# A change to a kernel

A Trainium2 kernel in raw Bass. Each change is traced through the code before it is run; then its result is given, and at the end why.

## The inputs

From the reference program:

~~~python
D_MODEL = 2048
BATCH = 1
SEQ = 1024
DEPTH = 1
DEC_BATCH = 8
DEC_SEQ = 4
PAST_LEN = 512
PAGE_SIZE = 128
D_MIX = D_MODEL
D_ATT = D_MIX // 2
D_SSM = D_MIX // 4
D_MEM = D_MIX - D_ATT - D_SSM
HEAD_DIM = 128
N_HEADS = D_ATT // HEAD_DIM
N_KV_HEADS = 2
GQA = N_HEADS // N_KV_HEADS
N_IDX_HEADS = 16
IDX_DIM = 64
MAX_TOPK = 256
Q_BLOCK = 128
SSM_GROUP = 16
N_SSM_GROUPS = D_SSM // SSM_GROUP
SSM_STATE = 64
N_MEM = 256
N_MEM_HEADS = 4
MEM_HEAD_DIM = D_MEM // N_MEM_HEADS
EPS = 1e-6
SPLITS = (D_ATT, N_KV_HEADS * HEAD_DIM, N_KV_HEADS * HEAD_DIM, D_ATT, N_IDX_HEADS * IDX_DIM, IDX_DIM, N_IDX_HEADS, D_SSM, D_SSM, D_MEM, D_MEM)
D_IN = D_ATT * 2 + N_KV_HEADS * HEAD_DIM * 2 + N_IDX_HEADS * IDX_DIM + IDX_DIM + N_IDX_HEADS + D_SSM * 2 + D_MEM * 2
kernel_name = 'hymba_dsa_s5_memory_decoder_step'
~~~

The reference program's inputs, by name, type and shape:

~~~text
x_prompt: float32 [1, 1024, 2048]
x_sample: float32 [8, 4, 2048]
mem_prompt: float32 [1, 256, 2048]
cache_k: float32 [1, 40, 128, 2, 128]
cache_v: float32 [1, 40, 128, 2, 128]
cache_kidx: float32 [1, 40, 128, 64]
cache_mem_k: float32 [1, 8, 256, 4, 128]
cache_mem_v: float32 [1, 8, 256, 4, 128]
state_ssm_re: float32 [1, 8, 32, 64]
state_ssm_im: float32 [1, 8, 32, 64]
page_table: int32 [8, 4]
g_norm: float32 [1, 2048]
w_in: float32 [1, 2048, 5712]
g_mem: float32 [1, 2048]
w_mem_kv: float32 [1, 2048, 1024]
lam_re: float32 [1, 32, 64]
lam_im: float32 [1, 32, 64]
log_dt: float32 [1, 32]
b_re: float32 [1, 32, 64, 16]
b_im: float32 [1, 32, 64, 16]
c_re: float32 [1, 32, 16, 64]
c_im: float32 [1, 32, 16, 64]
d_skip: float32 [1, 32, 16]
w_glu: float32 [1, 512, 1024]
w_out: float32 [1, 2048, 2048]
g_final: float32 [2048]
~~~

## The kernel

This version passes the check below. Parts that the changes do not touch are left out, as marked.

~~~python
import math
from contextlib import ExitStack
import numpy as np
import concourse.bass as bass
from concourse import mybir
F32 = mybir.dt.float32
F16 = mybir.dt.float16
BF16 = mybir.dt.bfloat16
I32 = mybir.dt.int32
ALU = mybir.AluOpType
ACT = mybir.ActivationFunctionType
AX_X = mybir.AxisListType.X
P = 128
D_MODEL, SEQ, DEC_BATCH, DEC_SEQ, PAST_LEN, PAGE = 2048, 1024, 8, 4, 512, 128
HEAD_DIM, N_HEADS, N_KV, GQA = 128, 8, 2, 4
N_IDX, IDX_DIM = 16, 64
GROUPS, GROUP, STATE = 32, 16, 64
N_MEM, N_MEM_HEADS = 256, 4
D_SSM = D_MEM = 512
EPS = 1e-6
TOPK = min(256, SEQ // 4)
TOPK_S = min(256, (PAST_LEN + DEC_SEQ) // 4)
KT = D_MODEL // P
NS = DEC_BATCH * DEC_SEQ
TOK = SEQ + NS
QT = SEQ // P
PIECES = [(TOK // 3 * n, TOK // 3) for n in range(3)]
THIRDS = [(0, 384), (384, 384), (768, 256 + NS)]
LATE = (TOK - TOPK) // 2
LATE_PIECES = [(TOPK + LATE * n, LATE) for n in range(2)]
QI_CHUNKS = range(1, 9)
OFF_Q, OFF_K, OFF_V, OFF_GA = 0, 1024, 1280, 1536
OFF_QI, OFF_KI, OFF_U, OFF_GS, OFF_QM, OFF_GM = 2560, 3584, 3664, 4176, 4688, 5200
KIWI = IDX_DIM + N_IDX
SLAB = 256
CHUNK = 128
ROOT_H = 256.0
W_SHIFT = 2.0 ** -14
M_SHIFT = 2.0 ** -15
TINY = 1e-30
SPAN = 8
BLKS = SEQ // SPAN
BATCHES = 4
KEPT = [OFF_Q + SLAB * s for s in range(6)] + [OFF_QM, OFF_QM + SLAB]
GATE = [OFF_GA + SLAB * s for s in range(4)] + [OFF_GS, OFF_GS + SLAB, OFF_GM, OFF_GM + SLAB]
LOOP_SLABS = [c for s in range(0, 8, 2) for c in (KEPT[s], GATE[s], KEPT[s + 1], GATE[s + 1])]
def stored(col):
    for n, c in enumerate(LOOP_SLABS):
        if c <= col < c + SLAB:
            return 2 * n + (col - c) // P
    raise ValueError(col)
_pieces = [OFF_QI + SLAB * s for s in range(4)] + [OFF_U + SLAB * s for s in range(2)] + LOOP_SLABS
CHUNKS = [(OFF_KI, KIWI)] + [(c + d, CHUNK) for c in _pieces for d in (0, CHUNK)]
FIRST_U, FIRST_Z = 9, 13
START, PERIOD = 16, 7
# ... lines 56 to 62 stand in the diff
FIRST_S = 19
N_S = (len(CHUNKS) - FIRST_S) // 2
H1, H2 = PIECES[1][0], PIECES[2][0]
WIDTH = TOK // 3
OPERANDS = ("a11", "s2", "s3", "s1", "a12", "s4", "a21", "a22")
GROUPS_DONE = ("P1", "R1a", "P6", "P7", "P5", "R1b", "P2", "P3", "R2a", "R2b", "P4")
LAST_USE = dict(a11="R1a", s2="P6", s3="P7", s1="P5", a12="P2", s4="P3", a21="R2a", a22="P4")
ACT_READS = ("E1", "E6", "H", "R1", "C12", "R2")
DVE_READS = ("C22", "C11", "C21")
SUMS = ("s3", "s2", "s1", "s4")
SCALED = ("a11", "a21", "a22", "a12")
QUARTERS = ("a11", "a12", "a21", "a22")
SLOPES = [2.0 ** (-8.0 * (h + 1) / N_HEADS) for h in range(N_HEADS)]
WIDE = 4 * (2 * D_SSM + TOK)
def glu_rooms(wide):
    return (wide[:, 0:8 * D_SSM].rearrange("p (k n) -> p k n", k=4),
            wide[:, 8 * D_SSM:8 * D_SSM + 4 * TOK].rearrange("p (k n) -> p k n", k=4))
def last_stores(b):
    return 16 * (1 + (len(CHUNKS) - FIRST_U) // 2)
def load_chunk(eng, io, wb, w_loaded, c):
    col, w = CHUNKS[c]
    src = io["w_in"][0].rearrange("(k p) n -> p k n", p=P)[:, :, col:col + w]
    eng.dma_start(wb[:, c % 2, :, 0:w], src).then_inc(w_loaded[c % 2], 16)
TILES = 16
KEYS_BEFORE = [0, 0, 64, 64, 64, 64, 64, 16]
VALUES_BEFORE = 16
PER = TILES // BATCHES
POW = SPAN + 1
INVALID, PAD, REPLACED, CUT, FAR = -2e38, -2.2e38, -3e38, -2.5e38, -1e30
IDX_TILES = list(range(TOPK // P, QT))
IDX_OFF = {t: P * sum(x + 1 for x in IDX_TILES if x < t) for t in IDX_TILES}
IDX_COLS = P * sum(x + 1 for x in IDX_TILES)
ROUNDS = TOPK // 8
RANKS = IDX_TILES[::-1]
TWO_PI = 2 * np.pi
PI_A = 6.28125
PI_B = float(np.float32(np.round((TWO_PI - PI_A) * 2**20) / 2**20))
PI_C = float(np.float32(TWO_PI - PI_A - PI_B))
MAGIC = 1.5 * 2**23
PI_IN = float(np.nextafter(np.float32(np.pi), np.float32(0)))
class Link:
    def __init__(self, eng, sem, base=0):
        self.eng, self.sem, self.base, self.n = eng, sem, base, 0
    def on(self, eng):
        self.eng = eng
        return self
    def __call__(self, ins):
        ins.then_inc(self.sem, 1)
        self.n += 1
        self.eng.wait_ge(self.sem, self.base + self.n)
        return ins
def build_program(nc, io):
    top = ExitStack()
    def sb_in(ctx, name, shape, dt=F32):
        return ctx.enter_context(nc.sbuf_tensor(name, shape, dt))
    def sem(name):
        return top.enter_context(nc.semaphore(name))
    with top:
        dve_chain, pool_chain = Link(None, sem("dve_chain")), Link(None, sem("pool_chain"))
        ps = top.enter_context(nc.psum_tensor("ps", [P, 8, 512], F32))
        z_dram = nc.dram_tensor("z_scratch", (len(LOOP_SLABS) * 2, P, TOK), F32, kind="Internal").ap()
        u_dram = nc.dram_tensor("u_scratch", (D_SSM, TOK), F32, kind="Internal").ap()
        r_dram = nc.dram_tensor("inv_scratch", (N_KV * QT, P, GQA), F32, kind="Internal").ap()
        y_dram = nc.dram_tensor("y_scratch", (D_SSM, TOK), F32, kind="Internal").ap()
        s_dram = nc.dram_tensor("score_scratch", (P, IDX_COLS), F32, kind="Internal").ap()
        k_dram = nc.dram_tensor("kern_scratch", (GROUPS, GROUP, SPAN * GROUP), F32, kind="Internal").ap()
        ident = sb_in(top, "ident", [P, P])
        wis = sb_in(top, "wis", [P, QT + 1, N_IDX])
        cmin = sb_in(top, "cmin", [P, P])
        score = sb_in(top, "score", [P, IDX_COLS])
        ones = sb_in(top, "ones", [P, P])
        qi_s = sb_in(top, "qi_s", [P, N_IDX // 2, NS])
        k_room = sb_in(top, "k_room", [P, D_MODEL])
        wide = sb_in(top, "wide", [P, WIDE])
        ki_s = sb_in(top, "ki_s", [P, 2, NS])
        mid = ExitStack()
        with mid:
            h16 = sb_in(mid, "h16", [P, 2, KT, TOK], F16)
            h_unit = sb_in(mid, "h_unit", [P, 1])
            par = sb_in(mid, "par", [P, 5, TILES])
# ... lines 143 to 161 left out
            z_stored, glu_loaded = [sem(f"z_stored{b}") for b in range(2)], sem("glu_loaded")
# ... lines 163 to 166 left out
        with late:
            y_room = sb_in(late, "y_room", [P, (QT + 1) * D_MODEL])
            mixT = y_room[:, 0:KT * TOK].rearrange("p (k n) -> p k n", k=KT)
# ... lines 170 to 173 left out
            with ExitStack() as heads:
                kT = sb_in(heads, "kT", [P, N_KV, TOK])
# ... lines 176 to 188 left out
                with ExitStack() as by_token:
                    kv_tok = sb_in(by_token, "kv_tok", [P, QT + 1, 2 * N_KV * HEAD_DIM])
                    v_or_q = sb_in(by_token, "v_or_q", [P, N_KV * TOK])
# ... lines 192 to 459 left out
def block_b(nc, io, v, sem, sb_in):
# ... lines 461 to 466 left out
    with own:
# ... lines 468 to 508 left out
        zst = sb("zst", [P, 2, TOK])
        m8 = sb("m8", [P, 8])
        t_room = sb("t_room", [P, 15 * WIDTH])
        kw_f = t_room[:, 0:TOK]
# ... lines 513 to 541 left out
        z_stored, glu_loaded = v["z_stored"], v["glu_loaded"]
# ... lines 543 to 617 left out
        def _(sp):
            def load_u(t):
# ... lines 620 to 623 left out
                sp.wait_ge(z_stored[t % 2], 16 * (stores(FIRST_U + t) + 1))
# ... lines 625 to 629 left out
                src = rows[:, SEQ:TOK].rearrange("(g c) (q b) -> q c g b", c=GROUP, q=DEC_SEQ)
# ... lines 631 to 686 left out
            for i in range(N_S):
# ... lines 688 to 709 left out
                if i in STORE_RANKED:
                    n = STORE_RANKED[i]
# ... lines 712 to 723 left out
            for n in range(len(STORE_RANKED), len(RANKS)):
# ... lines 725 to 909 left out
        def _(act):
# ... lines 911 to 956 left out
            def evac_u(c, n, sub):
# ... lines 958 to 961 left out
                if n == 2:
                    outs.append((zst[:, sub, SEQ:TOK].rearrange("p (q b) -> p b q", q=DEC_SEQ), every,
                                 lambda src: src[:, w - NS:w].rearrange("p (b q) -> p b q", q=DEC_SEQ)))
                evac(c, n, outs)
            def evac_z(c, n, sub):
# ... lines 967 to 969 left out
                elif c in HEAD_OF:
# ... lines 971 to 973 left out
                    if n == 2:
                        last = nc.scalar.activation(zst[:, sub, SEQ:TOK], ps[:, n, w - NS:w], ACT.Copy, scale=unit[:, c % 4, 2:3])
# ... lines 976 to 1021 left out
            def evac_slab(i, name):
# ... lines 1023 to 1030 left out
                if c in HEAD_OF:
                    last = nc.scalar.activation(zst[:, sub, t0:t0 + w_p], ps[:, bank, 0:w_p], ACT.Copy, scale=u[sub][:, 3:4])
                    if w_p < w:
                        last = nc.scalar.activation(zst[:, sub, SEQ:TOK], ps[:, bank, w_p:w], ACT.Copy, scale=u[0][:, 2:3])
# ... lines 1035 to 1047 left out
            def store_slab(i, sub):
# ... lines 1049 to 1053 left out
                act.dma_start(z_dram[c - FIRST_Z], zst[:, sub, :]).then_inc(z_stored[sub], 16)
# ... lines 1055 to 1071 left out
            for c in QI_CHUNKS:
# ... lines 1073 to 1076 left out
                if c == 4:
                    act.wait_ge(kw_read, KW_READS)
                    act.dma_start(io["out_kidx_p"][0, 0].rearrange("(t p) d -> p t d", p=P), ki_out[:, 0:QT, :]).then_inc(z_stored[0], 16)
                    act.dma_start(io["out_kidx_s"][0].rearrange("b s d -> (b s) d"), ki_out[0:NS, QT, :]).then_inc(z_stored[1], 16)
# ... lines 1081 to 1122 left out
            for c in range(FIRST_U, FIRST_S):
# ... lines 1124 to 1133 left out
                act.wait_ge(z_stored[sub], 16 * stores(c))
# ... lines 1135 to 1161 left out
                act.dma_start(dst, zst[:, sub, :]).then_inc(z_stored[sub], 16)
            for i in range(N_S):
# ... lines 1164 to 1170 left out
                act.wait_ge(z_stored[0], 16 * stores(c))
# ... lines 1172 to 1177 left out
                act.wait_ge(z_stored[1], 16 * stores(c + 1))
# ... lines 1179 to 1219 left out
        def _(pool):
            link = v["pool_chain"].on(pool)
            TT = nc.gpsimd.tensor_tensor
            def make_sums(k):
# ... lines 1224 to 1229 left out
                TT(mine[:, 0:2 * WIDTH], h16[:, 0, k, H1:TOK], h16[:, 1, k, H1:TOK], ALU.add)
                link(TT(z, h16[:, 0, LATE_K + k, H2:TOK], h16[:, 1, LATE_K + k, H2:TOK], ALU.add))
# ... lines 1232 to 1270 left out
        def _(dve):
# ... lines 1272 to 1625 left out
            def low_last(k):
                dve.wait_ge(t_high, t_high_0 + LATE_K + k + 1)
                TT(h16[:, 1, k, H2:TOK], sums_a[:, k % 3 * WIDTH:(k % 3 + 1) * WIDTH], h16[:, 0, k, H2:TOK],
# ... lines 1629 to 1642 left out
            def combine(i, name):
# ... lines 1644 to 1653 left out
                if w_p < w:
                    z = zst[:, sub, SEQ:TOK]
                    last = STT(out=z, in0=ps[:, bank, w_p:w], scalar=u[0][:, 2:3], in1=z, op0=ALU.mult, op1=ALU.add)
                last.then_inc(added, 1)
            first_tile_alone = True
            for c in range(SUMS_AT, FIRST_S - 1):
                set_unit(c + 1)
                states_work.append(of_states(c))
                background(MADE_US if c == SUMS_AT else 12)
                low_sums(2 * (c - SUMS_AT))
                background(5)
                low_sums(2 * (c - SUMS_AT) + 1)
                background(3)
            states_work.append(of_states(FIRST_S - 1))
            background(3.5)
            low_sums(LATE_K - 2)
            background(3)
            set_slab_unit(0)
            low_sums(LATE_K - 1)
            for k in range(3):
                make_last(k)
            background(4)
            for i in range(N_S):
                c = FIRST_S + 2 * i
                first_tile_alone = False
                if i:
                    combine(i - 1, "C21")
                states_work.append(of_states(c))
                if i:
                    background(BACK[0])
                else:
                    background(9, ranking=False)
                    for k in range(6):
                        low_last(k)
                        if k + 3 < LATE_K:
                            make_last(k + 3)
                        if k == 2:
                            background(1, ranking=False)
                combine(i, "C22")
                states_work.append(of_states(c + 1))
                if i:
                    background(BACK[1])
                else:
                    background(1.5, ranking=False)
                    for k in range(6, LATE_K):
                        low_last(k)
                combine(i, "C11")
                background(BACK[2])
                if i + 1 < N_S:
                    set_slab_unit(i + 1)
                background(BACK[3])
            combine(N_S - 1, "C21")
            background(1000)
def block_c(nc, io, v, sem, sb_in):
    ident, ps, z_dram, y_dram, mixT, kT, kv_tok = (v[n] for n in ("ident", "ps", "z_dram", "y_dram", "mixT", "kT", "kv_tok"))
    own = ExitStack()
    with own:
        sb = lambda name, shape: sb_in(own, name, shape)
        w_glu, yT = glu_rooms(v["wide"])
        vT = v["v_or_q"][:].rearrange("p (g n) -> p g n", g=N_KV)
        q_t, kmq, q_loaded = v["v_or_q"], v["kmq"], v["q_loaded"]
        qmT = sb("qmT", [P, 4, TOK])
        sg = sb("sg", [P, 2, 384])
        ag = sb("ag", [P, 384])
        mem_kv = sb("mem_kv", [P, 2, 2, D_MEM])
        mkT_flat = v["y_room"][:, KT * TOK:KT * TOK + 4 * N_MEM]
        mkT = mkT_flat.rearrange("p (h n) -> p h n", h=4)
        pm = v["k_room"][:].rearrange("p (b h n) -> p b h n", b=2, h=4)
        pmT = mem_kv[:, 0, :, :].rearrange("p k (h n) -> p k h n", h=4)
        nmx = sb("nmx_c", [P, QT, 4])
        nb = sb("nb_c", [P, QT, 4])
        rs = sb("rs_c", [P, QT, 4])
        rinv = sb("rinv_c", [P, QT, 4])
        glu_loaded, z_stored = v["glu_loaded"], v["z_stored"]
        kv_loaded, mem_loaded, gate_s_loaded, gate_m_loaded, gate_a_loaded = (
            sem(n) for n in ("kv_loaded", "mem_loaded", "gate_s_loaded", "gate_m_loaded", "gate_a_loaded"))
        glu_mm, glu_sig, glu_used = sem("glu_mm"), sem("glu_sig"), sem("glu_used")
        kv_turned, kv_copied, kv_stored = sem("kv_turned"), sem("kv_copied"), v["kv_stored"]
        mk_turned, mk_copied = sem("mk_turned"), sem("mk_copied")
        s_mm, nb_ready, exp_done, p_ready = sem("s_mm_c"), sem("nb_ready_c"), sem("exp_done_c"), sem("p_ready_c")
        p_turned, p_copied = sem("p_turned_c"), [sem(f"p_copied_c{k}") for k in range(2)]
        o_mm, o_used = sem("o_mm_c"), sem("o_used_c")
# ... lines 1736 to 1741 stand in the diff
            return 0 if i == 1 else 2
        def pair(col):
            return z_dram[stored(col):stored(col) + 2].rearrange("c p n -> p c n")
# ... lines 1745 to 1763 stand in the diff
            sp.wait_ge(gate_a_loaded, 64)
            sp.wait_ge(kv_copied, QT + 1)
            for t in range(2):
                load_queries(sp, queries(q_t), z_dram, t, q_loaded)
            for n, name in enumerate(("out_k", "out_v")):
                part = slice(n * 256, n * 256 + 256)
                dst = io[name + "_p"][0, 0].rearrange("(t p) h d -> p t (h d)", p=P)
                sp.dma_start(dst, kv_tok[:, 0:QT, part]).then_inc(kv_stored, 16)
                dst = io[name + "_s"][0].rearrange("b s h d -> (b s) (h d)")
                sp.dma_start(dst, kv_tok[0:NS, QT, part]).then_inc(kv_stored, 16)
            sp.wait_ge(kv_stored, kv_stored_0 + 64)
            sp.wait_ge(score_back, score_back_0 + 16)
        @block.gpsimd
        def _(pool):
            link = v["pool_chain"].on(pool)
            link(nc.gpsimd.iota(kmq[:], pattern=[[1, SEQ]], base=-(SEQ - P), channel_multiplier=-1,
                                allow_small_or_imprecise_dtypes=True))
            link(nc.gpsimd.affine_select(out=kmq[:], in_=kmq[:], compare_op=ALU.is_ge, fill=FAR, base=SEQ - P,
                                         pattern=[[-1, SEQ]], channel_multiplier=1))
            pool.wait_ge(kv_turned, QT + 1)
            for g in range(N_KV):
                link(nc.gpsimd.tensor_scalar(kT[:, g, 0:SEQ], kT[:, g, 0:SEQ], SCALE, None, ALU.mult))
        @block.tensor
        def _(pe):
            def glu(i):
                c, n = GLU[i]
                t0, w = THIRDS[n]
                if i >= 2:
                    pe.wait_ge(glu_used, i)
                for a in range(2):
                    for k in range(4):
                        last = nc.tensor.matmul(ps[:, glu_bank(i) + a, 0:w], w_glu[:, k, a * D_SSM + c * P:a * D_SSM + (c + 1) * P],
                                                yT[:, k, t0:t0 + w], start=(k == 0), stop=(k == 3))
                last.then_inc(glu_mm, 1)
# ... lines 1798 to 1803 stand in the diff
                last.then_inc(s_mm, 1)
            def turn(u):
                pe.wait_ge(p_ready, u + 1)
                for k in range(2):
                    if u >= 1:
                        pe.wait_ge(p_copied[k], u)
                    for h in range(N_MEM_HEADS):
                        last = nc.tensor.transpose(ps[:, 4 + k, h * P:(h + 1) * P], pm[:, u % 2, h, k * P:(k + 1) * P], ident[:])
                    last.then_inc(p_turned, 1)
            def values(u):
                for k in range(2):
                    pe.wait_ge(p_copied[k], u + 1)
                if u >= 2:
                    pe.wait_ge(o_used, u - 1)
                for h in range(N_MEM_HEADS):
                    for k in range(2):
                        last = nc.tensor.matmul(ps[:, 6 + u % 2, h * P:(h + 1) * P], mem_kv[:, 1, k, h * P:(h + 1) * P],
                                                pmT[:, k, h, :], start=(k == 0), stop=(k == 1))
                last.then_inc(o_mm, 1)
            pe.wait_ge(glu_loaded, 32)
            glu(0)
            glu(1)
            pe.wait_ge(kv_loaded, 32)
            for t in range(QT + 1):
                n = P if t < QT else NS
                if t >= 2:
                    pe.wait_ge(kv_copied, t - 1)
                for a, src in enumerate((kT, kT, vT, vT)):
                    last = nc.tensor.transpose(ps[0:n, 4 + t % 2, a * P:(a + 1) * P], src[:, a % 2, t * P:t * P + n], ident[:])
                last.then_inc(kv_turned, 1)
            glu(2)
            pe.wait_ge(mem_loaded, 64)
            for h in range(N_MEM_HEADS):
                for k in range(2):
                    last = nc.tensor.transpose(ps[:, 6 + h // 2, (2 * (h % 2) + k) * P:(2 * (h % 2) + k + 1) * P],
                                               mem_kv[:, 0, k, h * P:(h + 1) * P], ident[:])
            last.then_inc(mk_turned, 1)
            pe.wait_ge(mk_copied, 1)
            pe.wait_ge(kv_copied, QT + 1)
            for s in range(QT + 1):
                if s < QT:
                    logits(s)
                if s:
                    turn(s - 1)
                glu(GLU_FIRST + s)
                if s:
                    values(s - 1)
        @block.scalar
        def _(act):
            def gate(i):
                w = THIRDS[GLU[i][1]][1]
                act.wait_ge(glu_mm, i + 1)
                if i >= 2:
                    act.wait_ge(glu_used, i - 1)
                nc.scalar.activation(sg[:, i % 2, 0:w], ps[:, glu_bank(i) + 1, 0:w], ACT.Sigmoid).then_inc(glu_sig, 1)
            gate(0)
            gate(1)
            for t in range(QT + 1):
                n = P if t < QT else NS
                act.wait_ge(kv_turned, t + 1)
                nc.scalar.activation(kv_tok[0:n, t, :], ps[0:n, 4 + t % 2, :], ACT.Copy).then_inc(kv_copied, 1)
            gate(2)
            act.wait_ge(mk_turned, 1)
            nc.scalar.activation(mkT_flat, ps[:, 6:8, :].rearrange("p a n -> p (a n)"), ACT.Copy).then_inc(mk_copied, 1)
            for s in range(QT + 1):
                if s >= 1:
                    u = s - 1
                    act.wait_ge(p_turned, 2 * u + 1)
                    if u:
                        act.wait_ge(o_mm, u)
                    nc.scalar.activation(pmT[:, 0, :, :].rearrange("p h n -> p (h n)"), ps[:, 4, :], ACT.Copy).then_inc(p_copied[0], 1)
                if s < QT:
                    act.wait_ge(nb_ready, s + 1)
                    if s >= 2:
                        act.wait_ge(p_turned, 2 * (s - 1))
                    for h in range(N_MEM_HEADS):
                        nc.scalar.activation(pm[:, s % 2, h, :], ps[:, h // 2, (h % 2) * N_MEM:(h % 2 + 1) * N_MEM],
                                             ACT.Exp, bias=nb[:, s, h:h + 1], scale=SCALE, accum_out=rs[:, s, h:h + 1]).then_inc(exp_done, 1)
                gate(GLU_FIRST + s)
        @block.vector
        def _(dve):
            link = v["dve_chain"].on(dve)
            TSC, TT = nc.vector.tensor_scalar, nc.vector.tensor_tensor
            def multiply(i):
# ... lines 1888 to 1893 stand in the diff
                o = mixT[:, 8 + c, 0:SEQ].rearrange("p (k j) -> p j k", j=SPAN)[:, t0 // BLKS:(t0 + w_p) // BLKS, :]
                x = ag[:, 0:w_p].rearrange("p (j k) -> p j k", k=BLKS)
                last = TT(o, o, x, ALU.mult)
                if w_p < w:
                    o = mixT[:, 8 + c, SEQ:TOK].rearrange("p (b q) -> p q b", q=DEC_SEQ)
# ... lines 1899 to 1908 stand in the diff
                    src = ps[:, 0:2, :].rearrange("p a (h n) -> p (a h) n", h=2)
                    link(nc.vector.tensor_reduce(nmx[:, s, :], src, AX_X, ALU.max, negate=True))
                    TSC(nb[:, s, :], nmx[:, s, :], SCALE, None, ALU.mult).then_inc(nb_ready, 1)
                if s >= 1:
                    u = s - 1
                    dve.wait_ge(p_turned, 2 * u + 2)
                    if u:
                        dve.wait_ge(o_mm, u)
                    nc.vector.tensor_copy(pmT[:, 1, :, :].rearrange("p h n -> p (h n)"), ps[:, 5, :]).then_inc(p_copied[1], 1)
                if s < QT:
                    dve.wait_ge(exp_done, 4 * (s + 1))
                    link(nc.vector.reciprocal(rinv[:, s, :], rs[:, s, :]))
                    TT(pm[:, s % 2, :, :], pm[:, s % 2, :, :], rinv[:, s, :].unsqueeze(2).to_broadcast([P, 4, N_MEM]),
                       ALU.mult).then_inc(p_ready, 1)
                multiply(GLU_FIRST + s)
# ... lines 1924 to 1929 stand in the diff
    return room[:, 0:2 * N_HEADS * P].rearrange("p (b h n) -> p b h n", b=2, h=N_HEADS)
def load_queries(eng, q_t, z_dram, t, q_loaded):
    for s in range(N_HEADS // 2):
        at = stored(OFF_Q + SLAB * s)
        src = z_dram[at:at + 2, :, t * P:(t + 1) * P].rearrange("c p n -> p c n")
        eng.dma_start(q_t[:, t % 2, 2 * s:2 * s + 2, :], src).then_inc(q_loaded[t % 2], 16)
def block_d(nc, io, v, sem, sb_in):
    ident, ps, z_dram, mixT, kT, kv_tok, score = (v[n] for n in ("ident", "ps", "z_dram", "mixT", "kT", "kv_tok", "score"))
    own = ExitStack()
    with own:
        sb = lambda name, shape: sb_in(own, name, shape)
        kmq, q_loaded = v["kmq"], v["q_loaded"]
        dist = sb("dist", [P, 3, SEQ])
        q_t = queries(v["v_or_q"])
        lg = sb("lg", [P, 2, SEQ])
        pr = v["wide"][:, 0:2 * GQA * SEQ].rearrange("p (a h n) -> p a h n", a=2, h=GQA)
        prT = sb("prT", [P, 2, GQA, P])
        HEADS = QT * N_HEADS
        nmx = sb("nmx_d", [P, HEADS])
        rs = sb("rs_d", [P, HEADS])
        rinv = sb("rinv_d", [P, HEADS])
        spread_inv = sb("spread_inv", [P, 2, GQA * P])
        r_dram = v["r_dram"]
        dist_ready = sem("dist_ready")
        s_mm, s_read = sem("s_mm_d"), sem("s_read_d")
        exp_done, rinv_ready = sem("exp_done_d"), sem("rinv_ready_d")
        rinv_written, rinv_spread, mix_scaled = sem("rinv_written"), sem("rinv_spread"), sem("mix_scaled")
        p_turned, p_copied = sem("p_turned_d"), [sem(f"p_copied_d{k}") for k in range(2)]
        o_mm, o_used = sem("o_mm_d"), sem("o_used_d")
        UNITS = [(t, g) for t in range(QT) for g in range(N_KV)]
        first_key_block = [sum(t + 1 for t, _ in UNITS[:u]) for u in range(len(UNITS) + 1)]
        STEPS = len(UNITS) + 2
        def blocks(u, j):
            if not 0 <= u < len(UNITS):
                return []
            kb = UNITS[u][0] + 1
            return [(u, k) for k in range(kb * j // GQA, kb * (j + 1) // GQA)]
        def turned_at(s, j):
            return blocks(s - 1, j)
        def valued_at(s, j):
            return turned_at(s, j - 1) if j else turned_at(s - 1, GQA - 1)
        block = own.enter_context(nc.Block(name="attend"))
        @block.sync
        def _(sp):
            sp.dma_start(v["pages"][:], io["page_table"].rearrange("b n -> (b n)").unsqueeze(0)).then_inc(v["pages_loaded"], 16)
            sp.dma_start(v["wi_dram"], v["wis"][0:NS, QT, :]).then_inc(v["wi_moved"], 16)
            sp.wait_ge(v["wi_moved"], 16)
            src = v["wi_dram"].rearrange("t h -> (t h)").rearrange("(p b r a) -> b a r p", b=2, r=NS, a=2)
            for b2 in range(2):
                for a in range(2):
                    m = 2 * b2 + a
                    sp.dma_start(v["wi_col"][NS * m:NS * (m + 1), :], src[b2, a], allow_slow_non_contiguous=True).then_inc(v["wi_moved"], 16)
            sp.wait_ge(v["pages_loaded"], 16)
            for u, (t, g) in enumerate(UNITS):
                if g == 0 and 1 <= t < QT - 1:
                    sp.wait_ge(s_mm, N_HEADS * t)
                    load_queries(sp, q_t, z_dram, t + 1, q_loaded)
                if 4 <= u < 4 + DEC_BATCH:
                    load_index_keys(sp, io, v, u - 4)
                if u == 12:
                    sp.wait_ge(dist_ready, len(IDX_TILES))
                if 12 <= u < 14:
                    load_keys(sp, io, v, u - 12, keys_room(score, 2048 * (u - 12)))
                sp.wait_ge(rinv_ready, u + 1)
                sp.dma_start(r_dram[u], rinv[:, GQA * u:GQA * (u + 1)]).then_inc(rinv_written, 16)
                sp.wait_ge(rinv_written, 16 * (u + 1))
                if u >= 2:
                    sp.wait_ge(mix_scaled, u - 1)
                sp.dma_start(spread_inv[:, u % 2, :], r_dram[u].rearrange("p j -> (p j)").partition_broadcast(P)).then_inc(rinv_spread, 16)
        @block.gpsimd
        def _(pool):
            link = v["pool_chain"].on(pool)
            def prepare(t):
                n = (t + 1) * P
                if t >= IDX_TILES[0] + 3:
                    pool.wait_ge(s_read, N_HEADS * (t - 2))
                d = dist[:, t % 3, 0:n]
                link(nc.gpsimd.tensor_scalar(d, score[:, IDX_OFF[t]:IDX_OFF[t] + n], CUT, FAR, ALU.is_ge, ALU.mult))
                nc.gpsimd.tensor_tensor(d, d, kmq[:, SEQ - n:SEQ], ALU.add).then_inc(dist_ready, 1)
            for t in IDX_TILES[:3]:
# ... lines 2010 to 2041 left out
            for u, (t, g) in enumerate(UNITS):
# ... lines 2043 to 2046 left out
                o = mixT[:, GQA * g:GQA * (g + 1), t * P:(t + 1) * P]
# ... lines 2048 to 2108 left out
        def _(dve):
# ... lines 2110 to 2118 left out
            def gate(u):
                t, g = UNITS[u]
                dve.wait_ge(o_mm, first_key_block[u + 1])
                o = mixT[:, GQA * g:GQA * (g + 1), t * P:(t + 1) * P]
# ... lines 2123 to 2161 left out
def block_e(nc, io, v, sem, sb_in):
    ident, ps, z_dram, mixT, kT, ki_s, score = (v[n] for n in ("ident", "ps", "z_dram", "mixT", "kT", "ki_s", "score"))
# ... lines 2164 to 2172 left out
    with own:
# ... lines 2174 to 2201 left out
        spare = v["y_room"][:, KT * TOK:KT * TOK + 6 * B * NS]
# ... lines 2203 to 2239 left out
        def _(sp):
            load_keys(sp, io, v, 2, key_room[2])
            for s in range(4):
                at = stored(OFF_Q + SLAB * s)
                sp.dma_start(q_s[:, 2 * s:2 * s + 2, :], z_dram[at:at + 2, :, SEQ:TOK].rearrange("c p n -> p c n")).then_inc(small_loaded, 16)
            for s in range(2):
                at = stored(OFF_QM + SLAB * s)
                sp.dma_start(qm_s[:, 2 * s:2 * s + 2, :], z_dram[at:at + 2, :, SEQ:TOK].rearrange("c p n -> p c n")).then_inc(small_loaded, 16)
# ... lines 2248 to 2277 left out
        def _(pe):
# ... lines 2279 to 2317 left out
            def scores(b):
# ... lines 2319 to 2325 left out
                for g in range(N_KV):
# ... lines 2327 to 2331 left out
                    last = nc.tensor.matmul(ps[key_strip(b), SMALL, half * NS:(half + 1) * NS], q_rows[:, b, g, :], kT[:, g, SEQ:TOK],
# ... lines 2333 to 2414 left out
        def _(act):
# ... lines 2416 to 2440 left out
            for b in range(B):
# ... lines 2442 to 2447 left out
                for k in range(KT // B * b, KT // B * (b + 1)):
                    if k:
                        act.wait_ge(mix_summed, k + sum(len(FIRST_AT[x]) for x in FIRST_AT if x <= b))
                    nc.scalar.activation(junk, mixT[:, k, 0:SEQ], ACT.Abs, accum_out=v["mix_size"][:, k:k + 1]).then_inc(mix_summed, 1)
# ... lines 2452 to 2487 left out
        def _(dve):
# ... lines 2489 to 2557 left out
            for h in range(4):
                for half in range(2):
                    at = SEQ + NS // 2 * half
                    o = mixT[:, 12 + h, at:at + NS // 2].rearrange("p (b q) -> p b q", q=S)
# ... lines 2562 to 2564 left out
            for g in range(N_KV):
                for half in range(2):
                    x = N_KV * half + g
                    src = ps[:, LOGIT_BANK + 1, x * P:(x + 1) * P].rearrange("p (b g j q) -> p j b g q", b=STRIPS, g=N_KV, j=GQA)
                    for w in range(2):
                        at = SEQ + NS // 2 * half + NS // 4 * w
                        o = mixT[:, GQA * g:GQA * (g + 1), at:at + NS // 4].rearrange("p j (b q) -> p j b q", q=S)
                        TT(o, o, src[:, :, 2 - 2 * w:4 - 2 * w, g, :], ALU.mult)
def w_slab(place):
    return place[:, 0:KT * SLAB].rearrange("p (k n) -> p k n", k=KT)
def first_halves(v):
    score = v["score"]
    return (w_slab(v["k_room"][:].bitcast(F16)),
            [score[:, 4 * SLAB * q:4 * SLAB * q + 2 * SLAB].bitcast(F16).rearrange("p (k n) -> p k n", k=4) for q in range(4)])
def w_out_slab(io, s):
    return io["w_out"][0].rearrange("(k p) n -> p k n", p=P)[:, :, s * SLAB:(s + 1) * SLAB]
def block_f(nc, io, v, sem, sb_in):
    ps, mixT, score, ones, mix_size, unit = (v[n] for n in ("ps", "mixT", "score", "ones", "mix_size", "unit_f"))
    own = ExitStack()
    with own:
        sb = lambda name, shape, dt=F32: sb_in(own, name, shape, dt)
        NSLAB = D_MODEL // SLAB
        m16 = sb("m16", [P, 2, KT, TOK], F16)
        wide, at = v["wide"], 2 * KT * SLAB
        w16 = wide[:, 0:at].bitcast(F16).rearrange("p (b s k n) -> p b s k n", b=2, s=2, k=KT)
        second_raw = wide[:, 0:KT * SLAB]
        raws = [w_slab(score), w_slab(second_raw)]
        w_hi, w_lo = first_halves(v)
        x_in = sb("x_f", [P, QT + 1, SLAB])
# ... lines 2594 to 2625 left out
        def slab(ap, s):
            return ap.rearrange("p (s n) -> p s n", n=SLAB)[:, bass.ds(s, 1), :].rearrange("p a n -> p (a n)")
        block = own.enter_context(nc.Block(name="out"))
        @block.sync
        def _(sp):
            sp.dma_start(raws[1], w_out_slab(io, 1)).then_inc(w_loaded, 16)
            for s in range(NSLAB):
# ... lines 2633 to 2639 left out
                cols = slice(s * SLAB, (s + 1) * SLAB)
# ... lines 2641 to 2654 left out
        def _(pe):
# ... lines 2656 to 2658 left out
            def slab_products(s, b, tiles=range(TILES_F), more=True):
                for i, t in enumerate(tiles, tiles[0]):
                    pe.wait_ge(banks_free, TILES_F * s + (i + 1))
                    if t == QT:
                        if isinstance(s, int) and s == 0:
                            pe.wait_ge(m_low, KT + 1)
                        for j, (mp, wp) in enumerate(PRODUCTS):
                            for k in range(KT):
                                last = nc.tensor.matmul(ps[strip(k), bank(b, i), 0:SLAB], m16[:, mp, k, SEQ:TOK], weights(s, b, wp, k),
# ... lines 2668 to 2670 left out
                    for k in range(KT):
                        if t == 0 and k % 4 == 0:
                            pe.wait_ge(w_split, 4 * (s - 1) + (k // 4 + 1))
                        for j, (mp, wp) in enumerate(PRODUCTS):
                            last = nc.tensor.matmul(ps[:, bank(b, i), 0:SLAB], m16[:, mp, k, t * P:(t + 1) * P],
# ... lines 2676 to 2679 left out
            def slab_by_depth():
                for k in range(SUMMED_AT + 1):
                    if k:
                        pe.wait_ge(m_low, k + 1)
                    for j, (mp, wp) in enumerate(PRODUCTS):
                        if k == 0 and j != 1:
                            pe.wait_ge(m_low if j else m_high, 1)
                        for t in range(RING):
                            nc.tensor.matmul(ps[:, bank(0, t), 0:SLAB], m16[:, mp, k, t * P:(t + 1) * P], weights(0, 0, wp, k),
# ... lines 2689 to 2692 left out
                for t in range(RING):
                    for k in range(SUMMED_AT + 1, KT):
                        for j, (mp, wp) in enumerate(PRODUCTS):
                            last = nc.tensor.matmul(ps[:, bank(0, t), 0:SLAB], m16[:, mp, k, t * P:(t + 1) * P], weights(0, 0, wp, k),
# ... lines 2697 to 2708 left out
        def _(dve):
# ... lines 2710 to 2723 left out
            for k in range(KT):
                dve.wait_ge(m_high, k + 1)
                STT(out=m16[:, 1, k, 0:SEQ], in0=mixT[:, k, 0:SEQ], scalar=unit[:, 0, 1:2], in1=m16[:, 0, k, 0:SEQ],
# ... lines 2727 to 2732 left out
            STT(out=m16[:, 1, :, SEQ:TOK], in0=mixT[:, :, SEQ:TOK], scalar=unit[:, 0, 3:4], in1=m16[:, 0, :, SEQ:TOK],
                op0=ALU.mult, op1=ALU.subtract).then_inc(m_low, 1)
            def add_strips(link, s, b, i):
                dve.wait_ge(y_mm, TILES_F * s + i + 1)
                out, sum_ = slab(y[0:NS, QT, :], s), x_in[0:NS, QT, :]
                for k in range(STRIPS):
                    last = STT(out=out, in0=ps[strip(k), bank(b, i), 0:SLAB], scalar=unit[0:NS, 1 + b, 3:4],
# ... lines 2740 to 2744 left out
            def add(link, s, b, t, i):
# ... lines 2746 to 2752 left out
                STT(out=slab(y[0:n, t, :], s), in0=ps[0:n, bank(b, i), 0:SLAB], scalar=unit[0:n, 1 + b, 2:3],
# ... lines 2754 to 2786 left out
            for i, t in enumerate(LAST_TILES):
                add(link, NSLAB - 1, 1, t, i)
                if i == 0:
                    dve.wait_ge(y_sq, 2 + TILES_F * (NSLAB - 2) + QT)
                    n = slice(0, D_MODEL - SLAB)
# ... lines 2792 to 2795 left out
            n = slice(D_MODEL - SLAB, D_MODEL)
# ... lines 2797 to 2799 left out
        def _(act):
# ... lines 2801 to 2825 left out
            for k in range(KT):
                nc.scalar.activation(m16[:, 0, k, 0:SEQ], mixT[:, k, 0:SEQ], ACT.Copy, scale=unit[:, 0, 1:2]).then_inc(m_high, 1)
                if k == 3:
                    nc.scalar.activation(sq_all[:, 0:KT * NS].rearrange("p (k n) -> p k n", k=KT), mixT[:, :, SEQ:TOK], ACT.Abs,
# ... lines 2830 to 2833 left out
            nc.scalar.activation(m16[:, 0, :, SEQ:TOK], mixT[:, :, SEQ:TOK], ACT.Copy, scale=unit[:, 0, 3:4]).then_inc(m_high, 1)
# ... lines 2835 to 2875 left out
~~~

## The check

Each version is built for the chip and then run in the instruction-level simulator with its race detector on. The run must end, and the outputs must be finite and agree with the reference within bounds. A version can fail by a data race, a semaphore race, a deadlock, NaN or inf, wrong values, a read of memory that it has not written, or a refusal by the build. The simulator fills memory that was never written with NaN and refuses most reads of bytes that still belong to an earlier tile. The race detector takes semaphore waits and drains, with what follows from them, as order. Queue order serves between TensorE's matmuls and transposes, except in the row-tile case below; on another engine it does not order a compute instruction's write after an earlier compute instruction's read, whatever the distance. It also counts as data races, when nothing orders them, two engines on one PSUM bank and 32-partition quadrant, reads included; two matmuls from different row tiles of one tiling mode into one bank and quadrant; and two Pool instructions in which different Q7 cores both read or both write the same 16 partitions, the cores being counted from each operand's start partition. A wait on an engine's compute instruction covers its earlier compute instructions. Most reads of SBUF or PSUM bytes last written under another tensor's name are refused, padding included.

## Change 1, to the kernel above

~~~diff
--- before.py
+++ after.py
@@ -56,7 +56,7 @@
 SCORED_AT = 17
 SUMS_AT = 15
 RANKS_FROM = 10
-STORE_RANKED = {1: 0, 4: 1, 7: 2, 9: 3, 11: 4}
+STORE_RANKED = {1: 0, 5: 1, 8: 2, 10: 3, 12: 4}
 MADE_US = 18
 BACK = (17.4, 5.0, 2.6, 9.2)
 Z_SHIFT = 2.0 ** -12
@@ -1736,6 +1736,8 @@
         SCALE = HEAD_DIM ** -0.5
         GLU = [(c, n) for c in range(4) for n in range(3)]
         GLU_FIRST = 3
+        FIRST_Q = QT // 2
+        rest_loaded, gate_s_rest = sem("rest_loaded"), sem("gate_s_rest")
         kv_stored_0 = 32 + 16 * (1 + len(RANKS))
         score_back, score_back_0 = v["g_col_loaded"], 16 * len(RANKS)
         def glu_bank(i):
@@ -1745,19 +1747,21 @@
         block = own.enter_context(nc.Block(name="mix_a"))
         @block.sync
         def _(sp):
-            for b in range(2):
-                sp.wait_ge(z_stored[b], last_stores(b))
             sp.dma_start(kT[:], pair(OFF_K)).then_inc(kv_loaded, 16)
             sp.dma_start(vT[:], pair(OFF_V)).then_inc(kv_loaded, 16)
-            for s in range(2):
-                sp.dma_start(mixT[:, 8 + 2 * s:10 + 2 * s, :], pair(OFF_GS + SLAB * s)).then_inc(gate_s_loaded, 16)
+            sp.dma_start(mixT[:, 8:10, :], pair(OFF_GS)).then_inc(gate_s_loaded, 16)
             for n, name in enumerate(("out_mk", "out_mv")):
                 src = io[name][0, 0].rearrange("(a p) h d -> p a (h d)", p=P)
                 sp.dma_start(mem_kv[:, n, :, :], src).then_inc(mem_loaded, 16)
+            for b in range(2):
+                sp.wait_ge(z_stored[b], last_stores(b))
             for s in range(2):
-                sp.dma_start(qmT[:, 2 * s:2 * s + 2, :], pair(OFF_QM + SLAB * s)).then_inc(mem_loaded, 16)
+                sp.dma_start(qmT[:, 2 * s:2 * s + 2, 0:FIRST_Q * P], pair(OFF_QM + SLAB * s)[:, :, 0:FIRST_Q * P]).then_inc(mem_loaded, 16)
             for s in range(2):
                 sp.dma_start(mixT[:, 12 + 2 * s:14 + 2 * s, :], pair(OFF_GM + SLAB * s)).then_inc(gate_m_loaded, 16)
+            sp.dma_start(mixT[:, 10:12, :], pair(OFF_GS + SLAB)).then_inc(gate_s_rest, 16)
+            for s in range(2):
+                sp.dma_start(qmT[:, 2 * s:2 * s + 2, FIRST_Q * P:TOK], pair(OFF_QM + SLAB * s)[:, :, FIRST_Q * P:TOK]).then_inc(rest_loaded, 16)
             for s in range(4):
                 sp.dma_start(mixT[:, 2 * s:2 * s + 2, :], pair(OFF_GA + SLAB * s)).then_inc(gate_a_loaded, 16)
             sp.dma_start(v["score"][:], v["s_dram"]).then_inc(score_back, 16)
@@ -1798,6 +1802,8 @@
             def logits(s):
                 if s:
                     pe.wait_ge(exp_done, 4 * s)
+                if s == FIRST_Q:
+                    pe.wait_ge(rest_loaded, 32)
                 for h in range(N_MEM_HEADS):
                     last = nc.tensor.matmul(ps[:, h // 2, (h % 2) * N_MEM:(h % 2 + 1) * N_MEM],
                                             qmT[:, h, s * P:(s + 1) * P], mkT[:, h, :], start=True, stop=True)
@@ -1888,6 +1894,8 @@
                 c, n = GLU[i]
                 t0, w = THIRDS[n]
                 dve.wait_ge(glu_sig, i + 1)
+                if c == 2:
+                    dve.wait_ge(gate_s_rest, 16)
                 TT(ag[:, 0:w], ps[:, glu_bank(i), 0:w], sg[:, i % 2, 0:w], ALU.mult).then_inc(glu_used, 1)
                 dve.wait_ge(glu_used, i + 1)
                 w_p = min(w, SEQ - t0)
@@ -1899,10 +1907,9 @@
                     x = ag[:, w_p:w].rearrange("p (q b) -> p q b", q=DEC_SEQ)
                     last = TT(o, o, x, ALU.mult)
                 link(last)
-            dve.wait_ge(gate_s_loaded, 32)
+            dve.wait_ge(gate_s_loaded, 16)
             for i in range(GLU_FIRST):
                 multiply(i)
-            dve.wait_ge(gate_m_loaded, 32)
             for s in range(QT + 1):
                 if s < QT:
                     dve.wait_ge(s_mm, s + 1)
@@ -1924,6 +1931,8 @@
                 if s >= 1:
                     u = s - 1
                     dve.wait_ge(o_mm, u + 1)
+                    if u == 0:
+                        dve.wait_ge(gate_m_loaded, 32)
                     o = mixT[:, 12:16, u * P:(u + 1) * P]
                     TT(o, o, ps[:, 6 + u % 2, :].rearrange("p (h n) -> p h n", h=4), ALU.mult).then_inc(o_used, 1)
 def queries(room):
~~~

### Trace

1. The hunks in order.
- `STORE_RANKED`: keys 4, 7, 9, 11 become 5, 8, 10, 12; SP loop `for i in range(N_S)` of block_b, stores of ranked scores.
- New `FIRST_Q = 4`, semaphores `rest_loaded`, `gate_s_rest`.
- SP of block_c: the `z_stored` waits move behind the loads of kT, vT, `mixT[:, 8:10]`, `mem_kv`; qmT is split at column 512; `mixT[:, 10:12]` comes later on `gate_s_rest`.
- PE `logits`: wait `rest_loaded >= 32` at s = 4.
- DVE `multiply`: wait `gate_s_rest >= 16` when c == 2.
- DVE: `gate_s_loaded` 32 becomes 16; the `gate_m_loaded` wait leaves the loop head.
- DVE: `gate_m_loaded >= 32` at u == 0 before the write of `mixT[:, 12:16]`.

2. `STORE_RANKED`. CHUNKS = 1 + 2·(4 + 2 + 16) = 45, so N_S = (45 − 19)//2 = 13 and i runs 0..12. Is key 12 reached? Yes, on the last trip. The length stays 5, RANKS has 6 entries (tiles 7..2), so `range(len(STORE_RANKED), len(RANKS))` still stores n = 5, and `kv_stored_0`, `score_back_0` are unchanged. The order n = 0..4 is kept, four stores only come one trip later. A cycle would need the producer to wait on the store before SP reaches that trip; lines 712 to 723 are left out.

3. Which `z_dram` chunks are read ahead of the moved waits? LOOP_SLABS: 0 Q0, 1 GA0, 2 Q1, 3 GA1, 4 Q2, 5 GA2, 6 Q3, 7 GA3, 8 K (1024), 9 GS0, 10 V (1280), 11 GS1, 12 QM0, 13 GM0, 14 QM1, 15 GM1. `stored` gives K → 16, 17; GS0 → 18, 19; V → 20, 21. With `z_dram[c - FIRST_Z]`, these are chunks c = 29, 30; 31, 32; 33, 34. In the slab loop c = 19 + 2i: K is i = 5, GS0 i = 6, V i = 7; the last trip i = 12 holds c = 43, 44 (GM1).

4. Are those stores complete before the early loads issue? The writer is `act.dma_start(z_dram[c - FIRST_Z], zst[:, sub, :]).then_inc(z_stored[sub], 16)`. ACT on each trip runs `act.wait_ge(z_stored[0], 16 * stores(c))` and `act.wait_ge(z_stored[1], 16 * stores(c + 1))` before reusing `zst`. From c = 9 on, 36 chunks split 18 per buffer, plus the one kidx store: `last_stores` = 16·(1 + 18) = 304, which agrees. Since `zst[:, sub]` is one buffer per sub, the wait on trip i must cover the store of trip i − 1 from that buffer. So ACT has seen V's stores (i = 7) complete on trip 8, and all through i = 11 on trip 12. The Trainium skill, "DMA: Bandwidth & Descriptors", states that the full increment means the data has landed. The order from ACT's waits to SP in block_c goes through the end of block_b or SP's waits on ACT in its own loop; those lines and the body of `stores` are left out. Printed evidence for ordering at block ends: block_d's Pool reads `kmq` and PE reads `kT`, written by Pool in block_c, and block_c's `kmq` iota starts with no wait. The last stores, i = 12, are the ones no ACT wait covers, and they belong to GM1, loaded after the moved waits.

5. Destinations of the early loads. `kT`, `v_or_q`, `y_room`, `mem_kv` are allocated after `mid` closes and can overlay block_b's memory, including `zst`, which the stores of c = 43, 44 may still be reading. Before, the `z_stored` waits ordered every block_c DMA after those reads. Does an early destination overlap `zst`? Per partition, `h16` is first in `mid`: 2·16·1056·2 = 67,584 bytes. `y_room` is first in `late`: 9·2048·4 = 73,728 bytes. `mixT[:, 8:10]` is bytes 33,792 to 42,240 of it, inside the old `h16`. kT (8,448), kv_tok (18,432), v_or_q (8,448), then qmT (16,896), sg (3,072), ag (1,536), `mem_kv` (8,192), with left-out tensors between them. `zst` (8,448 bytes) comes after lines 143 to 161 and 468 to 508, which are left out, so its offset cannot be formed. An overlap does not follow from the printed lines. The diff keeps qmT and the other mixT loads behind the waits; qmT's source (i = 9, 11) would not need them by step 4, which fits qmT as a tensor that lies over `zst`, but this is not shown. The point stays open.

6. `mem_loaded`. Increments: 2 for `mem_kv`, 2 for the first qmT halves = 64; `pe.wait_ge(mem_loaded, 64)` takes the full count. `out_mk`/`out_mv` sources are not stored on `z_stored` by any printed line; their writer is left out. logits(0..3) read `qmT[:, h, 0:512]`, which is loaded. logits(4) reads 512:640 after `rest_loaded >= 32`, the full count of two DMAs; logits(7) reads 896:1024, behind the same wait on PE. The two qmT writes cover disjoint columns. Runs are 2,048 and 2,176 bytes, contiguous, partition on dim 0, fp32 to fp32: legal for SP.

7. `multiply`. GLU[i] has c = i//3. i = 0..5 touch `mixT[:, 8]` and `[:, 9]`, covered by `gate_s_loaded >= 16`, now a single DMA. i = 6 (s = 3) is the first with c = 2 and waits `gate_s_rest >= 16`, one DMA covering 10:12. i = 7, 8 repeat a wait already met. i = 9..11 (c = 3, `mixT[:, 11]`) follow that wait on the same queue, so they are covered.

8. `gate_m_loaded`. The first DVE access to `mixT[:, 12:16]` is the TT at s = 1, u = 0, directly behind the new wait for 32, the total of two DMAs. u = 1..7 follow it. No other printed DVE instruction in the loop touches 12:16. The wait adds no operand.

9. Deadlock? SP issues every load before its first wait on this block's compute (`kv_copied`); its only earlier waits are `z_stored` at 304 and `gate_a_loaded`. All new waits on PE and DVE therefore depend on DMAs alone. Later blocks: columns 1024:1056 of `mixT[:, 12:16]` and all of 10:12 belong to DMAs whose full counts DVE waits for in this block, and `rest_loaded` is waited by PE, so none is left in flight. Two semaphores are added; the total cannot be formed.

10. Weighing. Every new count is a full count, and each split load has a wait ahead of its first reader. No fault is certain from the printed lines. The riskiest new accesses are the loads of kT, vT and `mem_kv` ahead of the `z_stored` waits: their sources are closed by `act.wait_ge(z_stored[0], 16 * stores(c))` and its twin on trips 6 to 8, and an overlap of their destinations with `zst` is possible but unshown; it would appear as a data race. The forecast is that the version passes.

Verdict before the run: it passes the check (chance of passing: 66 in 100).

### Result

The version passed the check. It also gave the right result on a Trainium2 chip.

## Why change 1 passed

A near version failed with a semaphore race:

~~~text
SemaphoreRace: DVE (I-13140) waits for semaphore $177 gate_s_loaded >= 16, which can be met by SP (I-12590) (incremented it to 16) and also by SP (I-12599) (incremented it to 32): on hardware the wait may pass after either.
~~~

From that version to this one:

~~~diff
--- before.py
+++ after.py
@@ -1738,5 +1738,5 @@
         GLU_FIRST = 3
         FIRST_Q = QT // 2
-        rest_loaded = sem("rest_loaded")
+        rest_loaded, gate_s_rest = sem("rest_loaded"), sem("gate_s_rest")
         kv_stored_0 = 32 + 16 * (1 + len(RANKS))
         score_back, score_back_0 = v["g_col_loaded"], 16 * len(RANKS)
@@ -1760,5 +1760,5 @@
             for s in range(2):
                 sp.dma_start(mixT[:, 12 + 2 * s:14 + 2 * s, :], pair(OFF_GM + SLAB * s)).then_inc(gate_m_loaded, 16)
-            sp.dma_start(mixT[:, 10:12, :], pair(OFF_GS + SLAB)).then_inc(gate_s_loaded, 16)
+            sp.dma_start(mixT[:, 10:12, :], pair(OFF_GS + SLAB)).then_inc(gate_s_rest, 16)
             for s in range(2):
                 sp.dma_start(qmT[:, 2 * s:2 * s + 2, FIRST_Q * P:TOK], pair(OFF_QM + SLAB * s)[:, :, FIRST_Q * P:TOK]).then_inc(rest_loaded, 16)
@@ -1896,5 +1896,5 @@
                 dve.wait_ge(glu_sig, i + 1)
                 if c == 2:
-                    dve.wait_ge(gate_s_loaded, 32)
+                    dve.wait_ge(gate_s_rest, 16)
                 TT(ag[:, 0:w], ps[:, glu_bank(i), 0:w], sg[:, i % 2, 0:w], ALU.mult).then_inc(glu_used, 1)
                 dve.wait_ge(glu_used, i + 1)
~~~

The gate load for `mixT[:, 8:12]` is split: `mixT[:, 8:10]` goes early on `gate_s_loaded`, `mixT[:, 10:12]` goes late, and DVE starts at `dve.wait_ge(gate_s_loaded, 16)`. That count proves the first half landed only if every other DMA that increments the semaphore is ordered after the wait or after the increment that the wait counts. The line that keeps it so is `.then_inc(gate_s_rest, 16)`, paired with `dve.wait_ge(gate_s_rest, 16)` at `c == 2`, first reached at i = 6.

In the near version both DMAs incremented `gate_s_loaded`, with no wait on the first between them. The message names the pair: the wait of I-13140 for `>= 16` can be met by I-12590 or by I-12599, the `8:10` and `10:12` loads in that order, since they are the only two DMAs on that semaphore. The unchanged code was protected by one wait for the full 32.

The rule comes from the message and from the Trainium skill, "DMA: Bandwidth & Descriptors": each DMA engine posts its own increment, so with two DMAs in flight on one semaphore the later one can fill a partial count while the earlier still has data to land. `multiply(0)` could then read stale gate values; no run of the near version on a chip is shown.

The other split loads wait for full counts: `mem_loaded` 64 (four DMAs), `rest_loaded` 32, `gate_m_loaded` 32.

The trace in hindsight. The forecast was right. Step 7 decided it: `gate_s_loaded >= 16` and `gate_s_rest >= 16` each cover one DMA; steps 6 and 8 confirmed the other full counts. Two steps hold a false statement, though neither changes the forecast. Step 9 says that SP issues every load before `sp.wait_ge(kv_copied, QT + 1)`, but the `load_queries` loads follow that wait; the claim holds for the loads that the new waits count. Step 10 says that the `z_stored` waits close the sources of kT, vT and `mem_kv`, but `mem_kv` is loaded from `out_mk` and `out_mv`, which no printed line stores on `z_stored`. Part of step 4's evidence for order at block ends is also weak: Pool's own `link` waits already order its read of `kmq`, and block_d's read of `kT` on PE is not printed. Steps 2, 4 and 5 rested on left-out lines, as did the writer of `out_mk`/`out_mv` in step 6; step 5's remark that qmT lies over `zst` was a guess that no run shows. The pass settles, for the race detector, that the early loads neither race the last `zst` stores nor read `z_dram` unordered, and that the moved `STORE_RANKED` keys close no cycle. The trace ranked the early loads as riskiest; the near version broke at the semaphore of step 7.

To carry over. When one load is split so that a consumer can start on the first part, count the DMAs that increment each semaphore and check that every wait takes the full count of those that can be in flight together. A wait for 16 on a semaphore that a second, unordered DMA also increments does not show that the first has landed.
